# A change to a kernel

A Trainium2 kernel in Tile. Each change is traced through the code before it is run; then its result is given, and at the end why.

## The inputs

From the reference program:

~~~python
D_MODEL = 1024
BATCH = 1
SEQ = 512
DEPTH = 1
N_META = 16
EPS = 1e-6
ATT_HEADS = 8
ATT_HEAD_DIM = 64
ATT_WIDTH = ATT_HEADS * ATT_HEAD_DIM
Q_BLOCK = 128
HGRN_HEADS = 8
HGRN_K = 128
HGRN_V = 128
HGRN_KEY_WIDTH = HGRN_HEADS * HGRN_K
HGRN_WIDTH = HGRN_HEADS * HGRN_V
HGRN_CHUNK = 64
N_GROUPS = 4
EXPERTS_PER_GROUP = 8
N_EXPERTS = N_GROUPS * EXPERTS_PER_GROUP
TOP_K = 2
EXPERT_FF = 512
MOE_BLOCK = 128
IN_SIZES = (ATT_WIDTH, ATT_WIDTH, ATT_WIDTH, ATT_HEADS, HGRN_KEY_WIDTH, HGRN_KEY_WIDTH, HGRN_WIDTH, HGRN_WIDTH, D_MODEL, D_MODEL)
IN_WIDTH = sum(IN_SIZES)
D_FF = 2816
FOURIER_GROUPS = 8
FOURIER_GROUP_DIM = 64
D_FOURIER = FOURIER_GROUPS * FOURIER_GROUP_DIM
D_SCONV = 512
SCONV_WIDTH = 3
DN_HEADS = 4
DN_HEAD_DIM = 128
D_DN = DN_HEADS * DN_HEAD_DIM
DN_CONV_WIDTH = 3
CHUNK = 64
N_BRANCH = 3
PROJ_SIZES = (D_FOURIER, 3 * D_SCONV, 3 * D_DN, D_DN, 2 * DN_HEADS, 2 * DN_HEADS, N_BRANCH * D_MODEL)
_drawn_inputs = setup_inputs
def setup_inputs(seed=0):
    out = dict(first_inputs(seed))
    for name, value in second_inputs(seed + 1).items():
        if name != "x":
            out[name + "_2"] = value
    return out
def setup_inputs(seed=0):
    import zlib
    import numpy as np
    out = dict(_drawn_inputs(seed))
    spreads = {}
    factors = {'hgrn_norm_w': 3.416, 'b_router_group': 6.093, 'b_router_expert': 4.662, 'dn_norm_2': 3.91}
    for name, (base, spread) in spreads.items():
        noise = np.random.default_rng([zlib.crc32(name.encode()), seed]).standard_normal(out[name].shape)
        drawn = base * np.exp(spread * noise) if base else spread * noise
        out[name] = jnp.asarray(drawn.astype(out[name].dtype))
    for name, factor in factors.items():
        out[name] = (out[name] * factor).astype(out[name].dtype)
    return out
~~~

## The kernel

This version passes the check below. Parts that the changes do not touch are left out, as marked.

~~~python
import numpy as np
from contextlib import ExitStack
from collections import deque
from itertools import chain
import concourse.bass as bass
import concourse.tile as tile
from concourse import mybir
F32 = mybir.dt.float32
F32R = mybir.dt.float32r
I32 = mybir.dt.int32
U8 = mybir.dt.uint8
BF = mybir.dt.bfloat16
AF = mybir.ActivationFunctionType
OP = mybir.AluOpType
AX = mybir.AxisListType
PSUM = bass.MemoryType.PSUM
P = 128
D = 1024
KT = D // P
NM = 16
S = 512
NT = S // P
T = NM + S
HT = T // 2
# ... lines 25 to 27 left out
NE = 32
# ... lines 29 to 49 left out
def fourier_tables():
    n = np.arange(HT)[None, :]
    tok = np.zeros((P, 2, 5, HT))
    for r in range(2):
        t = 2 * np.arange(HT)[:, None] + r
        a = 2.0 * np.pi * ((t * n) % T) / T
        for j, f in enumerate((np.cos(a), -np.sin(a))):
# ... lines 57 to 61 left out
    ch = np.zeros((P, 2, P))
    for j, f in enumerate((np.cos(a), np.sin(a))):
        for g in (0, 64):
            ch[g : g + 64, j, g : g + 64] = f / np.sqrt(T * 64.0)
    return tok.astype(np.float32), ch.astype(np.float32)
def shape_constants():
# ... lines 68 to 70 left out
    f = {
        "ident": (p == c),
        "ones": np.ones((P, P)),
# ... lines 74 to 91 left out
    for d in (f, fm, fd):
        off, cols, n = {}, [], 0
        for k, v in d.items():
            v = np.asarray(v, np.float32)
            off[k] = (n, v.shape[1])
            cols.append(v)
            n += v.shape[1]
        arrays.append(np.ascontiguousarray(np.concatenate(cols, 1)))
        offs.append(off)
    return arrays, offs
class Builder:
# ... lines 103 to 108 stand in the diff
            kw.setdefault("reuse_waits", "tile")
        return (es or self.es).enter_context(self.tc.tile_pool(name=name, bufs=bufs, **kw))
    def nm(self, s):
        self.uid += 1
        return f"{s}_{self.uid}"
    def t(self, pool, shape, dt=F32, tag=None, name=None):
        n = name or tag
        return pool.tile(list(shape), dt, tag=tag or name, name=self.nm(n))
    def dump(self, name, ap, view=None):
        if name in self.dbg:
            dst = self.dbg[name]
            self.nc.sync.dma_start(view(dst) if view else dst, ap)
# ... lines 121 to 123 left out
        self.C = {}
# ... lines 125 to 151 left out
    def constants(self, pool, j):
        src = self.io[f"consts{j}"]
        ct = self.t(pool, tuple(src.shape), name=f"consts{j}")
        self.nc.sync.dma_start(ct, src)
        for k, (a, w) in self.io["const_off"][j].items():
            self.C[k] = ct[:, a : a + w]
    def banks(self, g, x, s):
# ... lines 159 to 161 left out
        self.ps = self.pool("psum", 1, self.pes, space=PSUM)
    def ptile(self, tag, shape):
        return self.ps.tile(shape, F32, tag=tag, name=self.nm(tag), bufs=self.nb[tag])
# ... lines 165 to 168 left out
    def p1(self):
        return self.ptile("s", [P, 512])
    def ln_exp_table(self, after):
        nc = self.nc
        with self.tc.issue_after(after.ins):
# ... lines 174 to 183 left out
    def after(self, i, j):
        self.tc.add_manual_dep(
            i.ins, j.ins.name, mybir.DependencyInfo(mybir.DependencyClass.NoSync, mybir.DependencyReason.DATA), reason="table")
    def act(self, *args, **kw):
        i = self.nc.scalar.activation(*args, **kw)
        self.after(i, self.table)
        self.last_table_use = i
        return i
# ... lines 192 to 194 left out
    def slab(self, src, r0, kt, c0, ncol, pool=None, share=False):
        nc = self.nc
        wp = pool or self.wp
        def v(x):
            return x[:, : kt * ncol].rearrange("p (k c) -> p k c", k=kt)
        raw = v(wp.tile([P, self.WF], F32, tag="raw", name=self.nm("raw"), bufs=2 if pool else self.raws))
        hi = v(self.t(wp, (P, self.WF), F32R, tag="whi"))
        lo = v(self.t(wp, (P, self.WF), F32R, tag="wlo"))
        nc.sync.dma_start(raw, src[r0 : r0 + kt * P, c0 : c0 + ncol].rearrange("(k p) c -> p k c", p=P))
        self.parts = [], []
        step = max(1, 1024 // ncol)
        for a in range(0, kt, step):
            b = min(kt, a + step)
            self.parts[0].append(nc.scalar.copy(hi[:, a:b], raw[:, a:b]))
            lo_engine = nc.gpsimd if share and (a or share == 2) else nc.vector
            self.parts[1].append(lo_engine.tensor_tensor(lo[:, a:b], raw[:, a:b], hi[:, a:b].bitcast(F32), OP.subtract))
        return hi, lo
    def mm3(self, outs, w, kt, c0, m, x, slices):
        self.run(self.mm3_steps(outs, w, kt, c0, m, x, slices))
    @staticmethod
    def run(steps):
        for _ in steps:
            pass
    def mm3_steps(self, outs, w, kt, c0, m, x, slices, step=2):
        nc = self.nc
        wh, wl = w
        xh, xl = x
        for k in range(kt):
            if k and k % step == 0:
# ... lines 224 to 230 stand in the diff
    def split(self, hi, lo, src):
        self.nc.scalar.copy(hi, src)
        self.nc.vector.tensor_tensor(lo, src, hi.bitcast(F32), OP.subtract)
    def gemm(self, src, r0, kt, c0, ncols, x, full, evac, slabw=256, big=False):
        slabw = min(slabw, self.WF // kt)
        for s0 in range(0, ncols, slabw):
            wd = min(slabw, ncols - s0)
            w = self.slab(src, r0, kt, c0 + s0, wd)
            for m in range(0, wd, P):
                self.tile_mm(w, kt, m, x, full, lambda ap: evac((s0 + m) // P, ap), big)
    def slabs(self, src, r0, kt, c0, ncols):
        wd = min(ncols, self.WF // kt // P * P)
        nxt = self.slab(src, r0, kt, c0, wd)
        for s0 in range(0, ncols, wd):
            w = nxt
            for m in range(0, wd, P):
                if m + P == wd and s0 + wd < ncols:
                    nxt = self.slab(src, r0, kt, c0 + s0 + wd, wd)
                yield w, m, (s0 + m) // P
    def tile_mm(self, w, kt, m, x, full, evac, big=False):
        self.run(self.tile_steps(w, kt, m, x, full, evac, big))
    def tile_steps(self, w, kt, m, x, full, evac, big=False):
        if full:
            p = self.pg()
            yield from self.mm3_steps([p[:, 0, :HT], p[:, 1, :HT]], w, kt, m, P, x, [(0, HT), (HT, T)])
            evac(p[:, :, :HT])
        else:
            p = self.pg()[:, 0] if big else self.p1()
            n = x[0].shape[-1]
            yield from self.mm3_steps([p[:, :]], w, kt, m, P, x, [(n - S, n)])
            evac(p[:, :])
# ... lines 262 to 265 left out
    def block1(self, mix_es, h2es):
        nc, tc, io = self.nc, self.tc, self.io
        with ExitStack() as es:
# ... lines 269 to 276 left out
            with ExitStack() as e2:
                tp = self.pool("b1n", 2, e2)
                xt = tp.tile([P, KT, T], F32, tag="xt", name="xt", bufs=1)
                def load(j):
                    (a, b), = self.cols(T, j)
# ... lines 282 to 285 left out
                tiles = self.slabs(io["w_in"], 0, KT, 2568, 1024)
                tiles = chain([next(tiles)], tiles)
# ... lines 288 to 292 left out
            with ExitStack() as e2:
                self.mixers(e2, es, tiles)
# ... lines 295 to 299 left out
    def norm_split(self, tp, h, wcol, x, half):
        nc = self.nc
        (a, b), = self.cols(T, half)
        t = lambda tag: self.t(tp, (P, b - a), tag=tag)
        ss = t("ss")
        nc.scalar.activation(ss, h[:, 0, a:b], AF.Square)
        for k in range(1, KT):
            sq = t("sq")
            nc.scalar.activation(sq, h[:, k, a:b], AF.Square)
# ... lines 309 to 311 left out
        nc.tensor.matmul(p, self.C["ones"], ss, start=True, stop=False)
        nc.tensor.matmul(p, self.C["ones"], sq, start=False, stop=True)
        r = t("r")
        self.act(r, p, AF.Ln, scale=1.0 / D, bias=self.eps)
        self.act(r, r, AF.Exp, scale=-0.5)
# ... lines 317 to 321 left out
    def interleave(a, b, ratio):
        end = object()
        acc = 0.0
        while next(a, end) is not end:
# ... lines 326 to 330 left out
    def mixers(self, es, oes, tiles):
        nc, io, u = self.nc, self.io, self.u
# ... lines 333 to 339 left out
        two_ = [(next(tiles), self.pg()) for _ in range(2)]
        for j, cs in enumerate(self.cols(T)):
# ... lines 342 to 345 left out
        for w, c, m in tiles:
# ... lines 347 to 350 left out
        self.filled, self.hg, self.at, self.late = set(), {}, {}, None
# ... lines 352 to 354 left out
        some = lambda n: [self.gate_item(*g) for _, g in zip(range(n), gates)]
# ... lines 356 to 364 left out
        def hgrn():
            for j in range(4):
                need(("h", j))
                yield from self.hgrn_pair(hw, 2 * j, *self.hg[j])
                self.heads = 2 * j + 2
        def att():
            for j in range(4):
                while ("a", j) not in self.filled:
                    yield
                yield from self.att_pair(self.aw, j, *self.at[j])
# ... lines 375 to 378 left out
        while cores:
            for c in list(cores):
                if next(c, end) is end:
# ... lines 382 to 395 left out
    def filler(self, items):
        items = list(items)
        def load():
            for i, (f, src, key, ok) in enumerate(items):
                if ok():
                    items.pop(i)
                    return f, key, self.slab(*src)
        nxt = load()
        while nxt:
            f, key, w = nxt
            nxt = load()
            yield from f(w)
# ... lines 408 to 412 left out
    def gate_item(self, n, m):
        nc = self.nc
        def ev(p):
# ... lines 416 to 420 left out
            self.act(e, e, AF.Exp, scale=-1.0)
            self.act(e, e, AF.Ln, bias=1.0)
            nc.gpsimd.tensor_tensor(x, x, e, OP.subtract)
            def end():
                i = self.act(x, x, AF.Exp)
# ... lines 426 to 428 left out
        return lambda w: self.tile_steps(w, KT, 0, self.u, False, ev, True), self.w_tile((4616, 5640, 6664)[n] + m * P), ("g", n, m), lambda: True
    def flush(self, after=None):
        end, self.late = self.late, None
        if end:
            i = end()
            if after:
                self.after(i, after)
    def att_items(self, j):
# ... lines 437 to 439 left out
        def tile(shape, tag, full, ev):
            def f(w):
                x = self.t(self.aw, shape, tag=tag)
                st.append(x)
                return self.tile_steps(w, KT, 0, self.u, full, lambda p: ev(x, p), not full)
            return f
        return [
            (tile((P, S), "qa", False, lambda x, p: nc.scalar.mul(x, p, 0.125)), self.w_tile(j * P), None, ok),
            (tile((P, T), "ka", True, lambda x, p: nc.scalar.copy(self.two(x), p)), self.w_tile(512 + j * P), None, ok),
            (tile((P, 5, P), "va", True, lambda x, p: self.to_token_major(self.hq, p, x, 0)), self.w_tile(1024 + j * P), ("a", j), ok),
        ]
    def hgrn_items(self, hq, j):
# ... lines 452 to 454 left out
        for kind, c0 in ((0, 1544), (1, 3592)):
            for m in (0, 1):
                def f(w, kind=kind, m=m):
                    if m == 0:
                        st.append(self.t(hq, (P, 2, S), tag="q") if kind == 0 else self.t(hq, (P, 5, 256), tag="vt"))
                    x = st[-1]
                    if kind == 0:
                        ev = lambda p: nc.scalar.mul(x[:, m], p, float(np.float32(128 ** -0.5)))
                    else:
                        ev = lambda p: self.to_token_major(hq, p, x, m)
                    return self.tile_steps(w, KT, 0, self.u, kind == 1, ev, kind == 0)
                items.append((f, self.w_tile(c0 + 256 * j + m * P), ("h", j) if kind and m else None, lambda: self.heads >= 2 * j - 2))
        return items
    def att_setup(self, ap_, es):
        nc, io, C, V = self.nc, self.io, self.C, self.V
# ... lines 470 to 505 left out
    def att_out(self, xp):
# ... lines 507 to 514 left out
        for w, c, m in self.slabs(self.io["w_attn_out"], 0, 4, 0, D):
# ... lines 516 to 518 left out
            def ev(p):
# ... lines 520 to 538 left out
        nc, C, cd, ct = self.nc, self.C, self.cd, self.ct
# ... lines 540 to 611 left out
        nc, C, V = self.nc, self.C, self.V
# ... lines 613 to 719 left out
            nc.tensor.matmul(pn[:, :], C["ones"], sq, start=True, stop=True)
# ... lines 721 to 724 left out
    def block1_out(self, es):
        nc, io = self.nc, self.io
# ... lines 727 to 729 left out
        for w, c, m in self.slabs(io["w_hgrn_out"], 0, KT, 0, D):
# ... lines 731 to 734 left out
            def ev(p):
# ... lines 736 to 738 left out
            if m == KT - 1:
                first = self.slab(io["w_o"], 0, 1, 0, D)
# ... lines 741 to 744 left out
        raw = self.t(self.mr, (P, 2, D), tag="raw")
# ... lines 746 to 748 left out
        hi = self.mw.tile([P, D], F32R, tag="whi", name=self.nm("whi"), bufs=HL)
# ... lines 750 to 758 left out
        return self.t(pool, (P, 2, D), tag="raw")
# ... lines 760 to 779 left out
    def proj_residual(self, first):
        nc, io, h2 = self.nc, self.io, self.h2
# ... lines 782 to 786 left out
        def slab(k):
            if not k:
                return [a[:, 0] for a in first]
            if not raws:
                raws.extend(self.raw_slabs(io["w_o"][k * P : min(k + 2, KT) * P]))
            return self.split_slab(raws.pop(0))
# ... lines 793 to 816 left out
    def pow_rstd(self, dst, ss, scale=1.0 / D):
# ... lines 818 to 832 left out
    def route(self, rp):
        nc, io, C, V = self.nc, self.io, self.C, self.V
# ... lines 835 to 852 left out
        T, Lg, Lt, ca, cb, sq, fac, hi, lo, cl, st = ([] for _ in range(11))
# ... lines 854 to 896 left out
        add = self.adds
# ... lines 898 to 938 left out
        last = tt(keyg, key0.rearrange("p a b -> p (a b)").unsqueeze(1).to_broadcast([P, 8, 2 * NT]),
# ... lines 940 to 960 left out
        for n, src in enumerate((key0, gates)):
# ... lines 962 to 981 left out
        nc, C = self.nc, self.C
# ... lines 983 to 1012 left out
    def experts(self, es, early, routing):
        nc, io, C = self.nc, self.io, self.C
        self.mr3 = self.pool("moer3", RAWS3, es, side="right")
        xp = self.pool("ex", 2, es, side="right")
        self.nraw, self.held, self.wants, self.pe = 0, {}, deque(), None
# ... lines 1018 to 1070 left out
        for pr in range(NE // 2):
            last = pr == NE // 2 - 1
            ph = self.pg()
            def first(a, b):
# ... lines 1075 to 1094 left out
            with self.in_order():
                first(KT - 2, KT)
            if pr % 2:
                sx = sxn if not last else None
# ... lines 1099 to 1108 left out
            nc.scalar.activation(hs, hv[0], AF.Silu)
            nc.vector.tensor_tensor(hs, hs, hv[1], OP.mult)
            with self.in_order():
                for _ in range(3):
# ... lines 1113 to 1123 left out
        for c in range(2):
# ... lines 1125 to 1127 left out
            y.append(gated(py, gs))
        self.run(self.scatter([(os_, y)]))
        self.banks(2, 0, 4)
    def overflow(self):
        nc, tc, io, C = self.nc, self.tc, self.io, self.C
        tt, ts, stt = nc.vector.tensor_tensor, nc.vector.tensor_scalar, nc.vector.scalar_tensor_tensor
        count = nc.values_load(self.maxcount[0:1, 0:1], min_val=0, max_val=S)
        a, b, w, y = (x[:, r] for x in [self.raw_tile() for _ in range(2)] for r in range(2))
# ... lines 1136 to 1141 left out
        with tc.If(count > CAP):
# ... lines 1143 to 1148 left out
            with tc.For_i(CAP, count, CAP):
# ... lines 1150 to 1154 left out
                with tc.For_i(0, NE, 1) as e:
                    ts(kb, kr, base, None, OP.subtract)
# ... lines 1157 to 1177 left out
                    nc.scalar.activation(hu, ph[:ROWS, 0], AF.Silu)
# ... lines 1179 to 1198 left out
    def enter(self, xt, tp, rs, split):
        nc, h2 = self.nc, self.h2
        ss = self.t(tp, (P, 2, NT), name="css")
        for j in range(0, NT, 2):
            col = lambda a, n, i: a[:, n, i : i + 1]
            sq = lambda x, n, i: nc.scalar.activation(tp.tile([P, D], BF, tag="sq", name=self.nm("sq"), bufs=1), x, AF.Square, accum_out=col(ss, n, i))
            for i in range(j, j + 2):
                q = sq(h2[:, i], 0, i)
                if i == 0:
                    for x in split[0][0]:
                        self.after(q, x)
            for i in range(j, j + 2):
                m = nc.vector.tensor_tensor(xt[:, i], h2[:, i], self.nrow[:, 0], OP.mult)
                if j:
                    self.after(m, last)
# ... lines 1214 to 1218 left out
            for i in range(j, j + 2):
                last = nc.vector.scalar_tensor_tensor(h2[:, i], xt[:, i], col(rs, 1, i), self.nrow[:, 1], OP.mult, OP.mult)
            if j == 0:
                for x in split[1][0]:
                    self.after(x, q)
                yield
            for x in split[1][1][j // 2 : j // 2 + 1]:
                self.after(x, r)
        self.pow_rstd(rs[:, 0], ss[:, 0])
    def meta2(self):
# ... lines 1229 to 1236 left out
        for k in range(KT):
            nc.tensor.matmul(p[:, :NM], self.C["ones"], x[:, k], start=k == 0, stop=k == KT - 1)
# ... lines 1239 to 1244 left out
    def to_features(self, src, i, put):
        pt = self.pg()
        for k in range(KT):
            self.nc.tensor.transpose(pt[:, k // 4, (k % 4) * P : (k % 4 + 1) * P], src[:, k * P : (k + 1) * P], self.C["ident"])
        for a in range(2):
            put(4 * a, pt[:, a].rearrange("p (k t) -> p k t", k=4))
    def enter_steps(self, h, x, xt, rs):
# ... lines 1252 to 1257 left out
        for i in range(NT):
            nc.scalar.mul(xt[:, i], xt[:, i], rs[:, 0, i : i + 1])
            self.to_features(xt[:, i], i, lambda k, p: nc.scalar.copy(h[:, k : k + 4, c(i)], p))
# ... lines 1261 to 1300 left out
    def block2(self):
        nc, V, io = self.nc, self.V, self.io
# ... lines 1303 to 1305 left out
        with ExitStack() as es:
# ... lines 1307 to 1309 left out
            self.u2 = x
# ... lines 1311 to 1320 left out
                next(enter)
                nc.sync.dma_start(h[:, :, :NM], io["m2T"].rearrange("(k p) t -> p k t", p=P))
                self.split(x[0][:, :, :NM], x[1][:, :, :NM], self.meta)
                pre = self.enter_steps(h, x, xt, rs)
                next(pre)
                self.run(enter)
            hp = self.pool("ffh", 1, fes)
# ... lines 1328 to 1334 stand in the diff
            self.weave(gemm, [(3, step(ch[0])), (9, uf(0)), (14, step(ch[0])), (15, uf(1))])
            fes.close()
            def leave():
                self.dump("hb1", h, fm)
                res.close()
                hes.close()
                ses.close()
                self.release_h2()
                self.h = self.merged = self.t(self.pool("b2r", 1, es, side="right"), (P, KT, S), name="hres")
            gemm, acc = self.mixer2(res, ses, ch[1], first, leave)
            xp = self.pool("b2z", 1, es)
            x3 = (self.t(xp, (P, KT, S), F32R, name="x3h"), self.t(xp, (P, KT, S), F32R, name="x3l"))
# ... lines 1347 to 1354 stand in the diff
            self.weave(gemm, [(3, step(ch[0]))])
            self.run(ch[1])
            ses.close()
            res.close()
    def cols(self, n, half=None):
        if half is not None:
            return [(half * n // 2, (half + 1) * n // 2)]
        return [(0, HT), (HT, T)] if n == T else [(0, S)]
    def prod(self, w, kt, m, x, n, half, evac):
        cs = self.cols(n, half)
        if len(cs) == 2:
            p = self.pg()
            o = [p[:, 0, :HT], p[:, 1, :HT]]
            v = p[:, :, :HT]
            view = self.two
        else:
            (a, b), = cs
            v = (self.p1() if half is not None else self.pg()[:, 0])[:, : b - a]
            o = [v]
# ... lines 1374 to 1379 stand in the diff
        n = 0
        for _ in steps:
            n += 1
            while calls and calls[0][0] <= n:
                calls.pop(0)[1]()
        for _, f in calls:
            f()
    def norm_pool(self, es):
        self.np = self.pool("nrm", 2, es, side="right")
        self.sumsq, self.lastsq = [None, None], [None, None]
    def square_sum(self, y, n, k, half):
        nc = self.nc
        for j in range(2) if half is None else (half,):
            (a, b), = self.cols(n, j)
            if k == 0:
                self.sumsq[j] = self.t(self.np, (P, b - a), tag="s")
                nc.scalar.activation(self.sumsq[j], y[:, a:b], AF.Square)
            else:
                sq = self.t(self.np, (P, b - a), tag="q" if k < KT - 1 else "l")
                nc.scalar.activation(sq, y[:, a:b], AF.Square)
                if k < KT - 1:
                    nc.gpsimd.tensor_tensor(self.sumsq[j], self.sumsq[j], sq, OP.add)
                else:
                    self.lastsq[j] = sq
    def norm_chain(self, h, ys, n, half, gout, gin, x, then):
        nc = self.nc
# ... lines 1406 to 1450 stand in the diff
            self.first.append(self.slab(wi, 0, KT, c, 256, share=2))
            parts.append(self.parts)
        self.first_split = parts
    def ffn(self, es, n, x, H, acc, wi, wo, pre):
        nc = self.nc
        tp = self.pool("fft", 2, es)
        def finish(i, sa, su, view, half):
# ... lines 1458 to 1463 stand in the diff
                    sa = self.t(tp, (P, n), tag="sa")
                    def ev(p, view):
                        self.last_fn = nc.scalar.activation(view(sa), p, AF.Silu)
                    yield from self.prod(w[1], KT, m * P, x, n, half, ev)
                    if m and ahead:
                        ahead()
# ... lines 1470 to 1486 stand in the diff
        for part, nf in enumerate(parts):
            end = part == len(parts) - 1
            gate = None
            for s0 in range(0, nf, 2):
                c0 = (f0 + s0) * P
                nxt = []
                if part or s0:
                    gate = gate or self.slab(wi, 0, KT, c0, 256)
                    w = (self.slab(wi, 0, KT, self.FF + c0, 256), gate)
                    ahead = lambda: nxt.append(self.slab(wi, 0, KT, c0 + 256, 256) if s0 + 2 < nf else self.slab(wo, f0 * P, nf, 0, 256))
                    self.run(unit(s0, w, ahead=ahead))
# ... lines 1498 to 1500 left out
            def tile(w, k, half=None):
                def ev(p, view):
                    a = acc[:, k]
                    if part == 0:
                        nc.scalar.copy(view(a), p)
                    else:
                        nc.vector.tensor_tensor(view(a), view(a), p, OP.add)
                    if end:
                        self.square_sum(a, n, k, half)
                return self.prod(w, nf, k % 2 * P, H, n, half, ev)
            ws = []
            nxt = gate
            for k in range(0, KT, 2):
# ... lines 1514 to 1518 left out
                if k + 2 < KT:
                    nxt = self.slab(wo, f0 * P, nf, (k + 2) * P, 256)
# ... lines 1521 to 1525 left out
        def rest():
            for w, k in ws:
                yield from tile(w, k, 1)
        return rest()
    def mixer2(self, res, ses, pre, first, leave):
        nc, io = self.nc, self.io
        fm = lambda d: d.rearrange("(k p) t -> p k t", p=P)
        m = [a[:, :, :S] for a in self.u2]
        with ExitStack() as es:
            y = self.delta_net(es, pre, first, leave)
# ... lines 1536 to 1544 left out
            def tile(w, k, half=None):
                def ev(p, view):
                    nc.scalar.copy(view(acc[:, k]), p)
                    self.square_sum(acc[:, k], S, k, half)
                return self.prod(w, KT, k % 2 * P, m, S, half, ev)
            ws = []
            for j in range(4):
                w = self.slab(io["w_out_2"], 0, KT, 256 * j, 256)
                for k in (2 * j, 2 * j + 1):
                    if j < 2:
                        self.run(tile(w, k))
                    else:
                        ws.append((w, k))
# ... lines 1558 to 1560 left out
        def rest():
            for w, k in ws:
                yield from tile(w, k, 1)
        return rest(), acc
    def last_branch(self, es, y, out):
        nc, io = self.nc, self.io
        tp = self.pool("brd", KT, es)
        ths = [self.t(tp, (P, S), tag="th") for _ in range(KT)]
        def tanh(m, p):
            self.last_fn = nc.scalar.activation(ths[m], p, AF.Tanh, scale=0.5)
        for w, c, m in self.slabs(io["w_in_2"], 0, KT, 4112 + 2 * D, D):
            self.tile_mm(w, KT, c, self.u2, False, lambda p: tanh(m, p), True)
        for w, c, m in self.slabs(io["w_dn_out_2"], 0, 4, 0, D):
            def ev(p):
# ... lines 1575 to 1578 left out
                nc.vector.scalar_tensor_tensor(out[1][:, m], t, 0.5, out[0][:, m].bitcast(F32), OP.mult, OP.subtract)
            self.tile_mm(w, 4, c, y, False, ev, True)
    def branch(self, es, name, kt, x, src, gate, first):
        nc, io = self.nc, self.io
        tp = self.pool("br" + name, 2, es)
        def tanh(j, p):
            self.last_fn = nc.scalar.activation(ths[j], p, AF.Tanh, scale=0.5)
        for s0 in range(0, D, 256):
            ths = {}
            for w, m, j in self.slabs(io["w_in_2"], 0, KT, 4112 + gate * D + s0, 256):
                ths[j] = self.t(tp, (P, S), tag="th")
                yield from self.tile_steps(w, KT, m, self.u2, False, lambda p: tanh(j, p), True)
            for w, m, j in self.slabs(io[src], 0, kt, s0, 256):
                d = self.merged[:, s0 // P + j]
                def ev(p):
                    if first:
                        nc.vector.scalar_tensor_tensor(d, ths[j], 1.0, p, OP.add, OP.mult)
                    else:
                        nc.vector.scalar_tensor_tensor(ths[j], ths[j], 1.0, p, OP.add, OP.mult)
                        nc.vector.tensor_tensor(d, d, ths[j], OP.add)
                yield from self.tile_steps(w, kt, m, x, False, ev, True)
    def fourier(self, pre, first, leave):
        nc, io, C = self.nc, self.io, self.C
        with ExitStack() as es:
            uf = self.t(self.pool("fou", 1, es), (P, 4, 2, HT), name="uf")
            def tile(j, half):
# ... lines 1605 to 1617 stand in the diff
            tp = self.pool("fot", 2, es)
            yf = (self.t(xp, (P, 4, S), F32R, name="yfh"), self.t(xp, (P, 4, S), F32R, name="yfl"))
            fch = self.t(xp, (P, 256), name="fch")
            nc.sync.dma_start(fch, io["fch"].rearrange("p a b -> p (a b)"))
            ft = self.t(xp, (P, 2, 5, HT), name="ft")
            nc.sync.dma_start(ft, io["ftok"])
            fh = self.t(xp, (P, 2, 5, HT), F32R, name="fth")
# ... lines 1625 to 1628 left out
            def channels(j):
# ... lines 1630 to 1632 left out
                for r in range(2):
                    p = self.p1()
                    for t in range(2):
                        nc.tensor.matmul(p[:, 256 * t : 256 * t + 256], uf[:, j, r, P * t : P * t + P], fch, start=True, stop=True)
                    for c in range(2):
                        nc.tensor.matmul(q[32 * c : 32 * c + 32, P * r : P * r + P], uf[:, j, r, HT - 32 :], fch[:, P * c : P * c + P], start=True, stop=True)
# ... lines 1639 to 1642 left out
            def tokens(j, ah, al):
                p = self.pg()
                for r in range(2):
                    for i in range(5):
                        n = P if i < 4 else 64
                        for l, w in ((ah, fh), (al, fh), (ah, fl)):
                            nc.tensor.matmul(p[:, r, :HT], l[:n, r, i], w[:n, r, i], start=i == 0 and l is ah and w is fh, stop=i == 4 and w is fl)
                    yield
                e = self.t(tp, (P, HT), tag="fe")
                nc.scalar.copy(e, p[:, 0, :HT])
                y = self.t(tp, (P, S), tag="fy")
                nc.vector.tensor_tensor(y[:, : HT - NM], e[:, NM:], p[:, 1, NM:HT], OP.add)
                nc.vector.tensor_tensor(y[:, HT - NM :], e, p[:, 1, :HT], OP.subtract)
                self.split(yf[0][:, j], yf[1][:, j], y)
            last = None
            for j in range(4):
                a = channels(j)
                yield
                if last:
                    yield from tokens(j - 1, *last)
                last = a
            yield from tokens(3, *last)
            self.dump("yf", yf[0].bitcast(F32), lambda d: d.rearrange("(k p) t -> p k t", p=P))
            yield from self.branch(es, "f", 4, yf, "w_fourier_2", 0, True)
# ... lines 1667 to 1671 left out
    def sconv(self):
        nc, io, V = self.nc, self.io, self.V
        two = self.two
        with ExitStack() as es:
            xp = self.pool("sc", 1, es)
            y = (self.t(xp, (P, 4, S), F32R, name="ysh"), self.t(xp, (P, 4, S), F32R, name="ysl"))
            with ExitStack() as e2:
                tp = self.pool("sct", 1, e2)
                for s0 in range(0, 512, 256):
                    cs = {}
                    for n, off in (("c", 1024), ("h", 1536), ("b", 512)):
                        for w, mo, m in self.slabs(io["w_in_2"], 0, KT, off + s0, 256):
                            j = s0 // P + m
                            if n == "c":
# ... lines 1686 to 1688 left out
                                yield from self.tile_steps(w, KT, mo, self.u2, True, lambda p: nc.scalar.copy(two(c[:, 1 : T + 1]), p))
                                cs[m] = c
                            elif n == "h":
                                ci = two(cs[m][:, 1 : T + 1])
                                yield from self.tile_steps(w, KT, mo, self.u2, True, lambda p: nc.vector.tensor_tensor(ci, ci, p, OP.mult))
                            else:
                                o = self.t(tp, (P, S), tag="co")
                                self.conv(o, cs[m], [V["sconv"][:, 4 * t + j : 4 * t + j + 1] for t in range(3)], NM, S)
                                yield from self.tile_steps(w, KT, mo, self.u2, False, lambda p: nc.vector.tensor_tensor(o, o, p, OP.mult), True)
                                self.split(y[0][:, j], y[1][:, j], o)
            self.dump("ysc", y[0].bitcast(F32), lambda d: d.rearrange("(k p) t -> p k t", p=P))
            yield from self.branch(es, "s", 4, y, "w_sconv_out_2", 1, False)
    def few_rows(self, pool, w, n, x):
        nc, C = self.nc, self.C
# ... lines 1703 to 1709 left out
        for k in range(KT):
            for i in range(2):
                for j, (a, b) in enumerate(self.cols(T)):
# ... lines 1713 to 1715 left out
        nc.scalar.copy(self.two(f), pf[: 2 * n, :, :HT])
# ... lines 1717 to 1726 left out
    def dn_scalars(self, kp, dp):
        nc, io, C, R = self.nc, self.io, self.C, self.R2
        with ExitStack() as e2:
            fp = self.pool("dnf", 1, e2, side="right")
            tk = yield from self.few_rows(fp, io["w_in_2"][:, 4096:4112], 16, self.u2)
# ... lines 1732 to 1739 left out
            self.act(az, az, AF.Exp, scale=-1.0)
            self.act(az, az, AF.Ln, bias=1.0)
            ea = self.t(fp, (P, 8), name="ea")
            self.act(ea, R["alog"], AF.Exp)
# ... lines 1744 to 1756 left out
            nc.tensor.matmul(pt2[:, 8:40], C["ones"], g[:, 1:], start=True, stop=True)
            nc.tensor.matmul(pt2[:, :8], C["ones"][:NM], g[:NM, 0], start=True, stop=True)
# ... lines 1759 to 1767 left out
            self.act(egc, gc, AF.Exp)
            nc.vector.tensor_scalar(egc, egc, -1.0, None, OP.mult)
            etot = self.t(kp, (P, 5, 8), name="etot")
            self.act(etot, tot, AF.Exp)
            ekd = self.t(kp, (P, 5, 8), name="ekd")
            nc.vector.tensor_tensor(ekd, tot, gc, OP.subtract)
            self.act(ekd, ekd, AF.Exp)
# ... lines 1775 to 1788 left out
    def delta_net(self, es, pre, first, leave):
        nc, io, C, V = self.nc, self.io, self.C, self.V
        two = self.two
        H = 4
# ... lines 1793 to 1801 left out
        f = self.fourier(pre, first, leave)
# ... lines 1803 to 1811 left out
        kt = self.t(kp, (P, 5, H * P), name="dkt")
        vt = self.t(kp, (P, 5, H * P), name="dvt")
        self.dnx = (q, k, kt, vt, oacc)
# ... lines 1815 to 1818 left out
        def sums(part, j):
            sq = self.t(tp, (P, T), tag="cv")
            nc.scalar.activation(sq, qk[part][:, j], AF.Square)
            def f():
                for a, b in self.cols(T):
                    pn = self.p1()
                    nc.tensor.matmul(pn[:, :HT], C["ones"], sq[:, a:b], start=True, stop=True)
                    nc.scalar.copy(rsum[:, j, a:b], pn[:, :HT])
            return f
        def l2(part, j):
# ... lines 1829 to 1831 left out
            self.act(r, r, AF.Exp, scale=-0.5)
            nc.vector.scalar_tensor_tensor(x, x, sc, r, OP.mult, OP.mult)
        def features():
            pend, last = [], None
            for part in (2, 1, 0):
                for w, mo, j in self.slabs(io["w_in_2"], 0, KT, 2048 + part * 512, 512):
# ... lines 1838 to 1840 left out
                    self.tile_mm(w, KT, mo, self.u2, True, lambda p: nc.scalar.copy(two(x[:, 1 : T + 1]), p))
# ... lines 1842 to 1844 left out
                    if part == 0:
                        if j == 0:
                            self.ln_exp_table(last)
                            for jj in range(H):
                                l2(1, jj)
                        pend.append(lambda j=j: self.dn_transpose(k[:, j], kt, j))
                    dst = qk[part][:, j] if part < 2 else self.t(tp, (P, T), tag="cv")
                    self.conv(dst, x, [V["dnconv"][:, 12 * t + 4 * part + j : 12 * t + 4 * part + j + 1] for t in range(3)], 0, T)
                    last = nc.scalar.activation(dst, dst, AF.Silu)
                    if part == 2:
                        pend.append(lambda dst=dst, j=j: self.dn_transpose(dst, vt, j))
# ... lines 1856 to 1876 left out
        with ExitStack() as e2:
# ... lines 1878 to 1881 left out
            for j in range(H):
                sqs.append(tp.tile([P, S], F32, tag="osq", name=self.nm("osq"), bufs=4))
# ... lines 1884 to 1888 left out
                    nc.tensor.matmul(pn[:, :], C["ones"], sqs[j], start=True, stop=True)
# ... lines 1890 to 1892 left out
            def ev(m, p):
# ... lines 1894 to 1903 left out
        nc, C = self.nc, self.C
# ... lines 1905 to 1910 left out
    def dn_core(self, es):
# ... lines 1912 to 1919 left out
        for i in range(NT):
            last = i == NT - 1
# ... lines 1922 to 1925 left out
    def dn_inverse(self, U, n, d):
        nc, C, w_ = self.nc, self.C, self.dw
        H = 4
# ... lines 1929 to 1987 left out
        py = v1(self.p1())
# ... lines 1989 to 1993 left out
    def dn_batch(self, c, d, last=False):
        nc, C, tc = self.nc, self.C, self.tc
        tt, stt = nc.vector.tensor_tensor, nc.vector.scalar_tensor_tensor
        q, k, kt, vt, oacc = self.dnx
        w_ = self.dw
        H = 4
# ... lines 2000 to 2119 left out
def build(nc, tc, io, dbg=None, stop=99):
# ... lines 2121 to 2137 left out
    arrays, io = {}, {"const_off": off}
# ... lines 2139 to 2141 left out
        io[name] = nc.dram_tensor(f"in_{name}_dram", a.shape, mybir.dt.from_np(a.dtype), kind="ExternalInput").ap()
# ... lines 2143 to 2147 left out
~~~

## The check

Each version is built for the chip and then run in the instruction-level simulator with its race detector on. The run must end, and the outputs must be finite and agree with the reference within bounds. A version can fail by a data race, a semaphore race, a deadlock, NaN or inf, wrong values, a read of memory that it has not written, or a refusal by the build. The simulator fills memory that was never written with NaN and refuses most reads of bytes that still belong to an earlier tile. Tile gives a tile its slot at its first write; tiles of one tag take their slots in the order in which the code first writes them, while other ready work may be reordered; a deadlock over slots is found when the kernel is built.

## Change 1, to the kernel above

~~~diff
--- before.py
+++ after.py
@@ -103,6 +103,7 @@
     def __init__(self, nc, tc, io, es, dbg=None):
         self.nc, self.tc, self.io, self.es, self.dbg = nc, tc, io, es, dbg or {}
         self.uid = 0
+        self.marks = {}
         self.last_act = None
     def pool(self, name, bufs, es=None, **kw):
         if kw.get("space") is not bass.MemoryType.DRAM:
@@ -224,7 +225,7 @@
                 yield
             for n, (ww, xx) in enumerate(((wh, xh), (wh, xl), (wl, xh))):
                 for o, (a, b) in zip(outs, slices):
-                    nc.tensor.matmul(
+                    self.marks[k] = nc.tensor.matmul(
                         o, ww[:, k, c0 : c0 + m], xx[:, k, a:b],
                         start=(k == 0 and n == 0), stop=(k == kt - 1 and n == 2),
                     )
@@ -1328,7 +1329,7 @@
             H = (self.t(hp, (P, 8, T), F32R, name="Hh"), self.t(hp, (P, 8, T), F32R, name="Hl"))
             gemm = self.ffn(fes, T, x, H, acc, io["ffn1_wi_2"], io["ffn1_wo_2"], pre)
             first = []
-            uf = lambda j: lambda: first.append(self.slab(io["w_in_2"], 0, KT, 256 * j, 256, share=True))
+            uf = lambda j: lambda: first.append(self.next_slab(io["w_in_2"], 256 * j, j))
             spill = lambda half, a, b: nc.sync.dma_start(fm(self.hd)[:, :, max(a - NM, 0) : b - NM], h[:, :, max(a, NM) : b])
             ch = [self.norm_chain(h, acc, T, j, gh[:, 8:16], g(2), x, spill) for j in range(2)]
             step = lambda c: lambda: next(c, None)
@@ -1347,8 +1348,8 @@
             h = self.h
             ch = [self.norm_chain(h, acc, S, j, g(3), g(4), x3, None) for j in range(2)]
             self.first = []
-            fw = lambda c: lambda: self.first.append(self.slab(io["ffn2_wi_2"], 0, KT, c, 256, share=True))
-            self.weave(gemm, [(3, step(ch[0])), (9, fw(self.FF)), (14, step(ch[0])), (15, fw(0))])
+            fw = lambda j: lambda: self.first.append(self.next_slab(io["ffn2_wi_2"], (self.FF, 0)[j], j))
+            self.weave(gemm, [(3, step(ch[0])), (9, fw(0)), (14, step(ch[0])), (15, fw(1))])
             gemm = self.ffn(es, S, x3, [a[:, :, :S] for a in x], acc, io["ffn2_wi_2"], io["ffn2_wo_2"], ch[1])
             self.dump("hb2", h, fm)
             ch = [self.norm_chain(h, acc, S, j, gh[:, 40:48], None, None, None) for j in range(2)]
@@ -1374,6 +1375,18 @@
             view = lambda y: y[:, a:b]
         yield from self.mm3_steps(o, w, kt, m, P, x, cs)
         evac(v, view)
+        yield
+    def prods(self, w, kt, ms, x, n, half, evacs):
+        (a, b), = self.cols(n, half)
+        ps = [self.p1()[:, : b - a] for _ in ms]
+        for k in range(kt):
+            if k and k % 2 == 0:
+                yield
+            for m, p in zip(ms, ps):
+                for e, (ww, xx) in enumerate(((w[0], x[0]), (w[0], x[1]), (w[1], x[0]))):
+                    self.marks[k] = self.nc.tensor.matmul(p, ww[:, k, m : m + P], xx[:, k, a:b], start=k == 0 and e == 0, stop=k == kt - 1 and e == 2)
+        for p, evac in zip(ps, evacs):
+            evac(p, lambda y: y[:, a:b])
         yield
     @staticmethod
     def weave(steps, calls):
@@ -1406,45 +1419,57 @@
         (a, b), = self.cols(n, half)
         w = b - a
         t = lambda tag: self.np.tile([P, w], F32, tag=tag, name=self.nm(tag), bufs=1 if len(tag) > 1 else 2)
-        def rstd(parts):
-            p = self.p1()
-            for i, q in enumerate(parts):
-                nc.tensor.matmul(p[:, :w], self.C["ones"], q, start=i == 0, stop=i == len(parts) - 1)
+        def total(p, parts, first, last):
+            i = [nc.tensor.matmul(p[:, :w], self.C["ones"], q, start=first and q is parts[0], stop=last and q is parts[-1]) for q in parts]
+            return i[0]
+        def rstd(p):
             r = t("r")
             self.act(r, p[:, :w], AF.Ln, scale=1.0 / D, bias=self.eps)
-            self.act(r, r, AF.Exp, scale=-0.5)
+            self.rstd_end = self.act(r, r, AF.Exp, scale=-0.5)
             return r
         s = self.sumsq[half]
-        r = rstd([s, self.lastsq[half]])
-        parts = [s]
+        p = self.p1()
+        total(p, [s, self.lastsq[half]], True, True)
+        r = rstd(p)
+        parts = []
         for k in range(KT):
             y = t("y")
             hk = h[:, k, a:b]
             nc.vector.scalar_tensor_tensor(y, ys[:, k, a:b], gout[:, k : k + 1], r, OP.mult, OP.mult)
-            nc.vector.tensor_tensor(hk, hk, y, OP.add)
+            self.sums_end = nc.vector.tensor_tensor(hk, hk, y, OP.add)
             if x is None:
                 nc.sync.dma_start(self.io["outT"][k * P : (k + 1) * P, a:b], hk)
-            elif k == 0:
-                nc.scalar.activation(s, hk, AF.Square)
             else:
-                q = t("q" if k < KT // 2 else f"q{k}")
+                q = t(f"q{k}") if k else s
                 nc.scalar.activation(q, hk, AF.Square)
-                if k < KT // 2:
-                    nc.gpsimd.tensor_tensor(s, s, q, OP.add)
-                else:
-                    parts.append(q)
+                parts.append(q)
         if then:
             then(half, a, b)
         if x is None:
             return
         yield
-        r = rstd(parts)
+        p = self.p1()
+        self.groups = [total(p, parts[i:j], i == 0, j == KT) for i, j in ((0, 3), (3, 6), (6, KT))]
+        r = rstd(p)
         for k in range(KT):
             y = t("y")
             nc.vector.scalar_tensor_tensor(y, h[:, k, a:b], gin[:, k : k + 1], r, OP.mult, OP.mult)
-            nc.scalar.copy(x[0][:, k, a:b], y)
-            (nc.gpsimd if k % 2 else nc.vector).tensor_tensor(x[1][:, k, a:b], y, x[0][:, k, a:b].bitcast(F32), OP.subtract)
+            c = nc.scalar.copy(x[0][:, k, a:b], y)
+            i = nc.vector.tensor_tensor(x[1][:, k, a:b], y, x[0][:, k, a:b].bitcast(F32), OP.subtract)
+            if k == KT - 3:
+                self.copies_end, self.parts_end = c, i
     FF = 2816
+    def among(self, *ks):
+        for i, k in zip(self.groups, ks):
+            self.after(i, self.marks[k])
+    def next_slab(self, src, c, j):
+        w = self.slab(src, 0, KT, c, 256)
+        for x in self.parts[1]:
+            self.after(x, self.parts_end if j else self.sums_end)
+        for x in self.parts[0]:
+            if j:
+                self.after(x, self.copies_end)
+        return w
     def ffn_first(self, wi):
         self.first, parts = [], []
         for c in (self.FF, 0):
@@ -1458,6 +1483,7 @@
             a, b = self.cols(n, half)[0][0], self.cols(n, half)[-1][1]
             nc.vector.tensor_tensor(view(sa), view(sa), su, OP.mult)
             self.split(H[0][:, i, a:b], H[1][:, i, a:b], sa[:, a:b])
+        fns = []
         def unit(i, w, half=None, ahead=None):
             if half is None:
                 for m in (0, 1):
@@ -1470,17 +1496,24 @@
                     yield from self.prod(w[0], KT, m * P, x, n, half, lambda p, view: finish(i + m, sa, p, view, half))
             else:
                 su = [self.t(tp, (P, n), tag="su") for _ in range(2)]
-                for m in (0, 1):
-                    yield from self.prod(w[0], KT, m * P, x, n, half, lambda p, view: nc.scalar.copy(view(su[m]), p))
+                if n == S:
+                    yield from self.prods(w[0], KT, (0, P), x, n, half, [lambda p, view, m=m: nc.scalar.copy(view(su[m]), p) for m in (0, 1)])
+                else:
+                    for m in (0, 1):
+                        yield from self.prod(w[0], KT, m * P, x, n, half, lambda p, view: nc.scalar.copy(view(su[m]), p))
                 for m in (0, 1):
                     sa = self.t(tp, (P, n), tag="sa")
                     def ev(p, view):
-                        nc.scalar.activation(view(sa), p, AF.Silu)
+                        fn = nc.scalar.activation(view(sa), p, AF.Silu)
+                        fns.append(fn)
                         finish(i + m, sa, view(su[m]), view, half)
                     yield from self.prod(w[1], KT, m * P, x, n, half, ev)
         step = lambda: next(pre, None)
         step()
-        self.weave(unit(0, self.first, 0), [(12, step)])
+        self.weave(unit(0, self.first, 0), [(9 if n == S else 12, step)])
+        if n == S:
+            self.among(1, 3, 5)
+            self.after(fns[0], self.copies_end)
         self.weave(unit(0, self.first, 1), [(4 * i, step) for i in range(1, 5)])
         f0 = 0
         parts = (8, 6, 8)
@@ -1605,13 +1638,14 @@
                 (a, b), = self.cols(T, half)
                 def ev(p, view):
                     nc.scalar.copy(uf[:, j, :, a // 2 : b // 2].rearrange("p r t -> p t r"), p.rearrange("p (t r) -> p t r", r=2))
-                return self.prod(first[j // 2], KT, j % 2 * P, self.u2, T, half, ev)
+                return ev
             def tiles(half):
-                for j in range(4):
-                    yield from tile(j, half)
+                for j in (0, 2):
+                    yield from self.prods(first[j // 2], KT, (0, P), self.u2, T, half, [tile(j, half), tile(j + 1, half)])
             step = lambda: next(pre, None)
             step()
-            self.weave(tiles(0), [(8, step)])
+            self.weave(tiles(0), [(5, step)])
+            self.among(4, 5, 6)
             self.run(tiles(1))
             leave()
             xp = self.pool("fo", 1, es)
~~~

### Trace

1. The hunks in order:
- `self.marks = {}` is added, and `mm3_steps` stores its latest matmul per `k`.
- Slabs loaded ahead go through `next_slab` (`raw`, `whi`, `wlo`), without `share=True`.
- `prods` is new: two PSUM tiles of tag `s` accumulate together.
- `norm_chain` keeps eight squares (tags `s`, `q1`..`q7`) and adds them by eight ones-matmuls. Its low parts move to VectorE.
- `among` and `next_slab` add NoSync edges.
- `ffn` uses `prods` for `n == S`, steps at 9, and adds edges on `groups` and `fns[0]`.
- `fourier` uses `prods` for pairs (0,1) and (2,3), steps at 5, and calls `among(4, 5, 6)`.

2. Direction of an edge. `act` calls `self.after(i, self.table)` for an activation that must follow the table load, so `after(i, j)` puts i behind j. Thus `among` puts the first ones-matmul of each group behind a marked product matmul, both on TensorE. The Trainium skill on TensorE states that matmuls start and complete in program order. Data dependencies are still traced by Tile, so a NoSync edge removes no wait. What remains to be tested is a cycle.

3. Arithmetic of `total`. `parts` holds s for k=0, then q1..q7, eight entries. The slices are 0:3, 3:6, 6:8. Start is true only at `parts[0]` of the first call, and stop only at q7. The first statistic is `[s, lastsq]` with both flags true, so it starts at s and stops at lastsq. Is s overwritten before that read? The square of `hk` for k=0 writes s after the matmul that reads it, and hk itself needs r from that matmul. Each square is counted once and none by GpSimd twice. The sum is the same as before, in another order.

4. Tags `q1`..`q7` have one buffer each. Could half 1 wait for ever for half 0? Half 0 reads them in its second step, at trip 14 of the preceding weave. Half 1 first writes them in the `step()` after that weave. The half 0 readers depend on nothing of half 1. Closed by that order. Width is 264 for T and 256 for S. New tags q1, q2, q3 cost at most 3 x 264 x 4 = 3168 bytes per partition before padding. The total cannot be formed, since pool sizes are left out.

5. `prods` banks. `p1` gives [P, 512] fp32, one whole bank. Two open accumulation groups therefore sit in different banks, and neither start flag clears the other's bits; the Trainium skill on PSUM confines the clearing to the output's bank. Trip k=0, e=0 starts both, k=7, e=2 stops both, and trips 1 to 6 add. Widths 264 and 256 fit. Does the pair need more `s` slots than exist? `self.banks(2, 0, 4)` is the last printed setting, giving 4. Two suffice for the pair itself.

6. `fourier`, order of emission. Each `prods` yields at k=2, 4, 6 and at its end, four yields. Yield 5 is in the second pair, with k=0 and 1 emitted. There `step` emits the norm groups, and k=2..7 follow. `among(4, 5, 6)` thus makes earlier traced ones-matmuls wait for later traced marks of the second pair. Do those marks depend on the groups? They read `first[1]` and `self.u2` columns of half 0, while the chain `pre` writes columns of half 1. Their PSUM tiles were first written at k=0, before the norm's tile in tag order. Slots: old norm A, pair B and C, pair D and A, new norm B after the first pair's copy. No path leads from the groups to the marks, so the forward edges are acyclic.

7. Only `i[0]` of each group gets an edge. Can `i[1]` run first? It accumulates into the same PSUM region, and Tile tracks the write after write, so it follows `i[0]`.

8. The evacuations in `fourier`: `ev` is called as `evac(p, lambda ...)` and takes `(p, view)`. Each `tile(j, half)` call closes over its own j, a, b. With p 264 wide, "(t r)" with r=2 gives 132 per parity, and the target is `a // 2 : b // 2`, 0:132 or 132:264. `first[0]` serves j=0,1 and `first[1]` serves j=2,3 at column 0 and P, as before.

9. `ffn` with n=512. Yields 1 to 4 are `prods`, 5 to 8 the product for m=0, 9 is k=2 of m=1. At 9 the step emits groups. Then k=2..7 renew the marks. `among(1, 3, 5)` takes marks[1] from before and marks[3], marks[5] from after, all of m=1. Their operands are `x` half 0 and PSUM already held. No cycle there.

10. `self.after(fns[0], self.copies_end)` is the sharpest edge: the Silu of m=0 waits for the copy of k=5 in half 1, which was traced later. Chain: copy, y, rstd, groups, marks[5] of m=1. Does any of these need Silu 0? Its PSUM slot D stays held. The m=1 product takes A, freed by the first rstd's Ln. The norm takes B, freed by the su[0] copy. VectorE's `finish` of m=0 was traced before the y operations and now waits for Silu 0; does it block them? Other ready work may be reordered, and y does not use tags `sa` or `su`. H is the old x, while the chain writes x3. The cycle suspected here does not close.

11. The table edges: Ln and Exp follow `self.table`. `self.last_fn` is set only in the `half is None` unit and the branches, not by `fns`. No printed edge puts the table behind Silu 0. The lines of `ln_exp_table` are partly left out.

12. `next_slab`: call 9 comes after step 3, so `sums_end` exists. Call 15 comes after step 14, so `copies_end` and `parts_end` are those of half 0. The lo parts and the named ends are all on VectorE, and the hi parts and copies on ScalarE. The half 0 chain needs no new slab. Columns match: 256*j for `w_in_2`, and (FF, 0) for `ffn2_wi_2`. All operands are in SBUF, which VectorE may read and write.

13. For ffn1, n is T, so the old products and step 12 remain, and `groups` is not touched.

14. Forecast: the riskiest access is the `fns[0]` edge onto a later copy. It is closed by the separate PSUM slots and separate x3 and H. What stays open is the unformed SBUF total with about 3 KiB more. The version is expected to pass.

Verdict before the run: it passes the check (chance of passing: 83 in 100).

### Result

The version passed the check. It also gave the right result on a Trainium2 chip.

## Why change 1 passed

A near version deadlocked:

~~~text
DeadlockException: Deadlock detected!
Tile whi_1953_13836 (needed by I-13839, InstTensorCopy from kernel.py::209) is waiting for a slot of tag 'whi' of pool 'w1024' (bufs=2); all of that tag's slots are held by whi_1943_13770, whi_1946_13776.
Tile raw_1967_13935 (needed by I-13938, InstDMACopy from kernel.py::204) is waiting for a slot of tag 'raw' of pool 'w1024' (bufs=3); all of that tag's slots are held by raw_1952_13835, raw_1957_13869, raw_1960_13875.
If the tiles on a line above must be live at the same time, raise bufs= for their tag or give some of them another tag.
  line 2177, in kernel: with tile.TileContext(nc) as tc:
~~~

From that version to this one:

~~~diff
--- before.py
+++ after.py
@@ -1484,4 +1484,5 @@
             nc.vector.tensor_tensor(view(sa), view(sa), su, OP.mult)
             self.split(H[0][:, i, a:b], H[1][:, i, a:b], sa[:, a:b])
+        fns = []
         def unit(i, w, half=None, ahead=None):
             if half is None:
@@ -1505,13 +1506,13 @@
                     def ev(p, view):
                         fn = nc.scalar.activation(view(sa), p, AF.Silu)
-                        if n == S and half == 0:
-                            self.after(fn, self.copies_end)
+                        fns.append(fn)
                         finish(i + m, sa, view(su[m]), view, half)
                     yield from self.prod(w[1], KT, m * P, x, n, half, ev)
         step = lambda: next(pre, None)
         step()
-        self.weave(unit(0, self.first, 0), [(4 if n == S else 12, step)])
+        self.weave(unit(0, self.first, 0), [(9 if n == S else 12, step)])
         if n == S:
             self.among(1, 3, 5)
+            self.after(fns[0], self.copies_end)
         self.weave(unit(0, self.first, 1), [(4 * i, step) for i in range(1, 5)])
         f0 = 0
@@ -1644,5 +1645,5 @@
             step = lambda: next(pre, None)
             step()
-            self.weave(tiles(0), [(4, step)])
+            self.weave(tiles(0), [(5, step)])
             self.among(4, 5, 6)
             self.run(tiles(1))
~~~

The sharpest risk is a group edge that meets tag order in PSUM. The stated rule of the check is that tiles of one tag are first written in code order. In `ffn`, `(9 if n == S else 12, step)` resumes the norm at yield 9: four yields from `prods`, four from the product for m=0, then k=2 of m=1. The m=1 tile of tag `s` has thus been written at k=0 before the norm asks for its own. So `self.among(1, 3, 5)` can hold the groups behind m=1. In `fourier`, `[(5, step)]` does the same: pair (2, 3) already has k=0 and 1 issued.

With 4 in both places, the norm's tile came before those product tiles. Its first write, `groups[0]`, had to follow `marks[1]` or `marks[4]` of a product whose tile could be written only after it: a cycle. `fns` goes with this move: at yield 9 the m=0 Silu is already traced, so its edge to half 1's `copies_end` must be added later.

The message names only tags `whi` and `raw`. Their held slots are likely downstream of products that never issue; it names neither the PSUM cycle nor which of the two places met it first.

The trace in hindsight. The forecast was right. Steps 6 and 9 decided it: "first written at k=0, before the norm's tile in tag order" and "PSUM already held". The counts hold on recount: four yields per pair, yield 9 at k=2 of m=1, and 3 x 264 x 4 = 3168 bytes. Step 14 names the `fns[0]` edge as the riskiest; the near version puts the weight on the group edges instead. The four slots of tag `s` in steps 5, 6 and 10 rested on a `banks` call from another part, and step 11 on left-out lines. The result settles the doubts over SBUF space and over a cycle, and the chip run gave the right values.

To carry over. When an ordering edge holds a tile's first write behind an instruction traced later, check whether that instruction's output tile has the same tag and is first written later in code order. Count the generator's yields to see which tile comes first.
